# A change to a kernel

A Trainium2 kernel in raw Bass. Each change is traced through the code before it is run; then its result is given, and at the end why.

## The inputs

From the reference program:

~~~python
D_MODEL = 1024
BATCH = 1
SEQ = 1024
DEPTH = 2
DEC_BATCH = 8
DEC_SEQ = 8
PAST_LEN = 8192
PAGE_SIZE = 128
N_EVEN = (DEPTH + 1) // 2
N_ODD = DEPTH // 2
HEAD_DIM = 64
SB_HEADS = 8
SB_WIDTH = SB_HEADS * HEAD_DIM
SB_BLOCK = 128
SSM_WIDTH = D_MODEL // 2
SSM_GROUP = 16
SSM_GROUPS = SSM_WIDTH // SSM_GROUP
SSM_STATE = 64
DIL_PATTERNS = ((128, 1), (512, 4), (2048, 16))
DIL_HEADS = 4
DIL_WIDTH = DIL_HEADS * HEAD_DIM
DIL_BLOCK = 128
ML_HEADS = 4
ML_HEAD_DIM = 128
ML_WIDTH = ML_HEADS * ML_HEAD_DIM
ML_CHUNK = 64
D_FF = 4 * D_MODEL
ROPE_THETA = 10000.0
LN_EPS = 1e-5
DN_ALPHA = (2 * DEPTH) ** 0.25
DN_BETA = (8 * DEPTH) ** -0.25
EVEN_IN = 3 * SB_WIDTH + SSM_WIDTH
EVEN_OUT = SB_WIDTH + SSM_WIDTH
ODD_IN = 3 * len(DIL_PATTERNS) * DIL_WIDTH + 4 * ML_WIDTH + 2 * ML_HEADS
ODD_OUT = DIL_WIDTH + ML_WIDTH
kernel_name = "hybrid_sb_s5_dilated_mlstm_step"
~~~

The reference program's inputs, by name, type and shape:

~~~text
x_prompt: float32 [1, 1024, 1024]
x_sample: float32 [8, 8, 1024]
cache_sb_kv: float32 [1, 640, 128, 2, 8, 64]
state_ssm: float32 [1, 8, 2, 32, 64]
cache_dil0_kv: float32 [1, 8, 128, 2, 4, 64]
cache_dil1_kv: float32 [1, 8, 512, 2, 4, 64]
cache_dil2_kv: float32 [1, 8, 2048, 2, 4, 64]
state_mlstm_c: float32 [1, 8, 4, 128, 128]
state_mlstm_n: float32 [1, 8, 4, 128]
state_mlstm_m: float32 [1, 8, 4]
page_table: int32 [8, 64]
w_in_even: float32 [1, 1024, 2048]
w_out_even: float32 [1, 1024, 1024]
sb_bias: float32 [1, 8]
ssm_lambda_re: float32 [1, 32, 64]
ssm_lambda_im: float32 [1, 32, 64]
ssm_log_dt: float32 [1, 32]
ssm_b_re: float32 [1, 32, 64, 16]
ssm_b_im: float32 [1, 32, 64, 16]
ssm_c_re: float32 [1, 32, 16, 64]
ssm_c_im: float32 [1, 32, 16, 64]
ssm_d: float32 [1, 32, 16]
ssm_w_glu: float32 [1, 512, 512]
w_in_odd: float32 [1, 1024, 4360]
w_out_odd: float32 [1, 768, 1024]
mlstm_b_if: float32 [1, 2, 4]
ln_mix_g: float32 [2, 1024]
ln_mix_b: float32 [2, 1024]
ln_ffn_g: float32 [2, 1024]
ln_ffn_b: float32 [2, 1024]
ffn_w1: float32 [2, 1024, 4096]
ffn_w2: float32 [2, 4096, 1024]
~~~

## The kernel

This version passes the check below. Parts that the changes do not touch are left out, as marked.

~~~python
from contextlib import ExitStack
import numpy as np
import concourse.bass as bass
import concourse.mybir as mybir
F32 = mybir.dt.float32
I32 = mybir.dt.int32
F32R = mybir.dt.float32r
ALU = mybir.AluOpType
ACT = mybir.ActivationFunctionType
AX = mybir.AxisListType
P = 128
SEQ = 1024
DB, DS = 8, 8
NSMP = DB * DS
NT = SEQ + NSMP
# ... lines 16 to 31 left out
class Kernel:
    def __init__(self, nc, io, ctx):
        self.nc, self.io, self.ctx = nc, io, ctx
# ... lines 35 to 42 left out
    def new_xT(self, name, ctx):
        self.xT_at = next_left(self.nc)
        self.xT = ctx.enter_context(self.nc.sbuf_tensor(name, [P, KD, NT], F32))
    def high_xT(self, name):
        return self.nc.alloc_sbuf_tensor_at(name, [P, KD, NT], F32R, offset=self.xT_at)
    def sem(self, name):
        self.sems.append(self.nc.alloc_semaphore(name))
        return self.sems[-1]
    def late_sem(self, name, value):
        sem = self.nc.alloc_semaphore(name)
        self.late.append((sem, value))
        return sem
    def next_stage(self):
        self.nc.clear_and_free_semaphores(self.sems)
        self.sems = []
        self.nc.all_engine_barrier()
class HighWeights:
    def __init__(self, raw_at, first, second):
        self.raw_at, self.pieces = raw_at, (first, second)
    def part(self, k):
# ... lines 63 to 65 left out
    def __init__(self, K, name, shape, source, side="right", at=None):
        self.K, self.source, self.ctx = K, source, ExitStack()
# ... lines 68 to 79 left out
def load_exp_and_ln(nc):
    nc.scalar.add_instruction(mybir.InstLoadActFuncSet(name=nc.get_next_instruction_name(), act_func_set_id=EXP_AND_LN,
                                                       engine=mybir.EngineType.Activation, ins=[], outs=[]))
class Chain:
    def __init__(self, eng, sem, base=0):
        self.eng, self.sem, self.n, self.base = eng, sem, 0, base
    def __call__(self, ins):
        self.n += 1
        ins.then_inc(self.sem, 1)
        self.eng.wait_ge(self.sem, self.base + self.n)
# ... lines 90 to 93 left out
def turn_and_project(K, T, xH, xL, qT_at, uT_at, I, space):
    nc, io = K.nc, K.io
    w_in = io["w_in_even"][0].rearrange("(k p) n -> p k n", p=P)
    RING, PIECES, NB = 4, 4, 6
    PK = KD // PIECES
    with ExitStack() as ctx:
        sb = lambda name, shape, dt=F32: ctx.enter_context(nc.sbuf_tensor("pe_" + name, shape, dt))
        at = lambda name, offset, dt: nc.alloc_sbuf_tensor_at("pe_" + name, [P, KD, HALF], dt, offset=offset)
# ... lines 102 to 178 left out
        with nc.Block() as block:
            @block.sync
            def _(sp):
# ... lines 182 to 189 left out
                def store(t, kind):
                    r = rows_of(t)
                    rows = (io["sb_kv_prompt"][0, 0, t * P:(t + 1) * P] if t < TT - 1
# ... lines 193 to 294 left out
        self.K = K
# ... lines 296 to 307 left out
        io = self.K.io
        sp.dma_start(self.table[:, :], io["page_table"].rearrange("b n -> (b n)").rearrange("(a n) -> a n", a=1)).then_inc(self.table_loaded, 16)
        for c, b, at, src in row_blocks():
# ... lines 311 to 315 left out
        for c, b, at, src in row_blocks():
# ... lines 317 to 342 left out
def stick_both(K, T, I, factors):
    nc, io = K.nc, K.io
    blocks = prompt_blocks()
    NB, NU, CH = len(blocks), 2 * len(blocks), PIECE * P
    with ExitStack() as ctx:
        sb = lambda name, shape, dt=F32: ctx.enter_context(nc.sbuf_tensor("ss_" + name, shape, dt))
        more = sb("kv", [P, LOOSE, 4, 2 * HW])
        I.kv = [K.x[:, 0:4, :], K.x[:, 4:8, :]] + [more[:, i] for i in range(LOOSE)]
# ... lines 351 to 360 left out
        pair = om[:, 0, :]
# ... lines 362 to 371 left out
        S = {n: K.sem("ss_" + n) for n in (
            "set", "qbd", "zn", "dve", "wn", "wnt", "wntc", "pvn", "newacc", "k_turned", "logits",
            "share", "kept", "summed", "weights", "w_turned", "wT_ready", "pv_done", "om", "sel", "out", "znc", "nkept", "nsh")}
# ... lines 375 to 793 left out
class SpaceInputs:
    def __init__(self, K, ctx):
        self.K = K
# ... lines 797 to 799 left out
        self.loaded = K.nc.alloc_semaphore("s5i_ld")
    LOADS = 7
    def load(self, sp):
        io, ld = self.K.io, self.loaded
        flat = lambda n: io[n][0].rearrange("g p -> (g p)").rearrange("(j p) -> p j", p=P)
        with self.K.nc.allow_non_contiguous_dma(reason="small"):
# ... lines 806 to 815 left out
        self.K, self.I = K, I
# ... lines 817 to 829 left out
        io = self.K.io
        with self.K.nc.allow_non_contiguous_dma(reason="small"):
# ... lines 832 to 873 left out
        a.activation(m8, lrdt, ACT.Exp, scale=float(LC)).then_inc(self.mag_set, 1)
# ... lines 875 to 974 left out
def state_space(K, T, I, F):
    nc, io = K.nc, K.io
    uT = T["uT"]
    K.sems.extend([I.loaded, F.c_loaded, F.h0_loaded])
    with ExitStack() as ctx:
# ... lines 980 to 998 left out
        W = LC * SJ * SC
# ... lines 1000 to 1002 left out
        G = [g.rearrange("p (r n) -> p r n", r=2) for g in (work[:, 0, 0:2 * QUARTER * NCH],
                                                            cpad[:, :, :, :].rearrange("p r j c -> p (r j c)"))]
# ... lines 1005 to 1007 left out
        S = {n: K.sem("s5_" + n) for n in ("padz", "kz", "caz", "own",
                                           "cturn", "cS", "hturn", "h0", "wturn", "bT", "kd", "KT", "xd", "xc", "cat", "ca",
                                           "tapped", "rin", "pin", "scan", "pback", "Hset", "Hn", "yd", "yc", "lastr", "fin", "fturn", "osem", "sto")}
# ... lines 1011 to 1253 left out
    nc, io = K.nc, K.io
# ... lines 1255 to 1316 left out
def project_and_norm(K, tag, weights, kt, residual, gain, bias, high_part, low, ahead, given=None, high_w=None):
    nc, io = K.nc, K.io
# ... lines 1319 to 1332 left out
        centred, scaled, normed, turned, high, split = (K.sem(f"{tag}_{n}") for n in ("cen", "scl", "nrm", "trn", "high", "low"))
# ... lines 1334 to 1517 left out
def feed_forward(K, tag, layer, xH, xL, first_w1, gain, bias, rows, behind=None):
    nc, io = K.nc, K.io
# ... lines 1520 to 1890 left out
WINDOWS = ((128, 1), (512, 4), (2048, 16))
DILH = 4
# ... lines 1893 to 1900 left out
    r, at = t * P // (SEQ // step), t * P % (SEQ // step)
    return slice(at * step + r, (at + P - 1) * step + r + 1, step)
class FirstGroup:
    def __init__(self, K, G, weights, ahead):
        self.K, self.G, self.weights, self.ahead = K, G, weights, ahead
# ... lines 1906 to 1920 left out
        K, G, nc = self.K, self.G, self.K.nc
        at = lambda name, shape, offset, dt=F32: nc.alloc_sbuf_tensor_at("dp_" + name, shape, dt, offset=offset)
# ... lines 1923 to 1946 left out
        G = self.G
        self.ahead.start(sp)
        for t, (part, dst) in self.stores.items():
# ... lines 1950 to 1990 left out
    def low_pieces(self, v, ks):
        for k in ks:
            v.wait_ge(self.w_high, k + 1)
            v.tensor_tensor(self.wl[:, k, :], self.w[:, k, :], self.wh[:, k, :].bitcast(F32), ALU.subtract).then_inc(self.w_split, 1)
# ... lines 1995 to 1997 left out
    def low_values(self, v):
        v.wait_ge(self.v_high, 1)
        v.tensor_tensor(self.wvl[:, :, :], self.wv[:, :, :], self.wvh[:, :, :].bitcast(F32), ALU.subtract).then_inc(self.v_split, 1)
    def low_tile(self, v, t):
        r = rows_of(t)
        v.wait_ge(self.x_high, t + 1)
        v.tensor_tensor(self.xl[t % 2][:, :, 0:r], self.given(t), self.xh[t % 2][:, :, 0:r].bitcast(F32), ALU.subtract).then_inc(self.x_split, 1)
# ... lines 2005 to 2047 left out
        G = self.G
# ... lines 2049 to 2058 left out
def dilated_both(K, G, g, weights, ahead):
    nc, io = K.nc, K.io
# ... lines 2061 to 2066 left out
    before = [tile_tokens(g - 1, t).start >= tile_step(g - 1) for t in range(NTL)]
    with ExitStack() as ctx:
# ... lines 2069 to 2087 left out
        ld, qk_done, v_done, products, rotated, v_copied, turned, copied, v_stored, q_kept = (
            K.sem(tag + n) for n in ("ld", "qk", "v", "ab", "rot", "vc", "trn", "cp", "vs", "qkp"))
        mask_ld, logits, z_ready, m_ready, exps, probs, lse_ready, w_turned, pT_ready, out_done, o_copied, l_turned, l_copied, dv, lg = (
            K.sem(tag + n) for n in ("mld", "lgt", "z", "m", "e", "p", "lse", "t", "pT", "o", "oc", "lt", "lc", "dv", "lg"))
# ... lines 2092 to 2109 left out
        with nc.Block() as block:
            @block.sync
            def _(sp):
                sp.dma_start(wv[:, :, :], w_in[:, :, 2 * DW:3 * DW]).then_inc(v_loaded, 16)
                sp.dma_start(rope[:, :, :, :], io["c_rope"][g]).then_inc(ld, 16)
# ... lines 2115 to 2117 left out
                for t in range(TT):
                    for part, dst in stores(t):
                        sp.wait_ge(rotated, t + 1)
                        sp.dma_start(dst[:, 0, :], qk[part, t % 2, DW:2 * DW]).then_inc(k_stored[t % 2], 16)
                        sp.wait_ge(v_copied, t + 1)
                        sp.dma_start(dst[:, 1, :], vd[part, t, :] if t < TT - 1 else vds[:, :]).then_inc(v_stored, 16)
# ... lines 2124 to 2208 left out
            def _(v):
# ... lines 2210 to 2220 left out
                def centre(u):
# ... lines 2222 to 2231 left out
                    v.sem_inc(m_ready, 1)
# ... lines 2233 to 2244 left out
                def low_tile(t):
                    r = rows_of(t)
                    v.wait_ge(x_high, t + 1)
                    v.tensor_tensor(xl[t % 2][:, :, 0:r], given(t), xh[t % 2][:, :, 0:r].bitcast(F32), ALU.subtract).then_inc(x_split, 1)
                low_tile(0)
                for k in range(KD):
                    v.wait_ge(w_high, k + 1)
                    v.tensor_tensor(wl[:, k, :], w[:, k, :], wh[:, k, :].bitcast(F32), ALU.subtract).then_inc(w_split, 1)
                for k in range(KD):
                    v.wait_ge(v_high, k + 1)
                    v.tensor_tensor(wvl[:, k, :], wv[:, k, :], wvh[k].bitcast(F32), ALU.subtract).then_inc(v_split, 1)
                v.wait_ge(mask_ld, 16)
                v.wait_ge(ld, 16)
# ... lines 2258 to 2284 left out
            def _(a):
# ... lines 2286 to 2300 left out
                def logarithm(u):
                    a.wait_ge(probs, u + 1)
                    a.activation(l[:, u % 2, :], l[:, u % 2, :], ACT.Ln).then_inc(lg, 1)
# ... lines 2304 to 2348 left out
        mm = pe.matmul(bank[:, 0:nn], w[:, k, at:at + P], xT[:, k, n0:n0 + nn], start=(k == 0), stop=(k == KD - 1))
    return mm
DECAYED = 3 + 1 + 3 + 1 + 2 + 3
def last_prompt_and_rows(K, G, weights, next_weights, first_keys):
    nc, io = K.nc, K.io
# ... lines 2354 to 2360 left out
    with ExitStack() as ctx:
# ... lines 2362 to 2365 left out
        m, sums, rl, lse = (sb(n, [P, ZN, DILH]) for n in ("m", "sums", "rl", "lse"))
# ... lines 2367 to 2369 left out
        mask_ld, logits, z_ready, m_ready, exps, probs, lse_ready, w_turned, pT_ready, out_done, o_copied, l_turned, l_copied, own, lg = (
            K.sem(tag + n) for n in ("mld", "lgt", "z", "m", "e", "p", "lse", "t", "pT", "o", "oc", "lt", "lc", "dv", "lg"))
        at = [K.x_at]
# ... lines 2373 to 2378 left out
        gs, before, end_m, ends, one, m_out, wo = (row(n, [MH, NSMP]) for n in ("gs", "bf", "em", "ends", "one", "mo", "wo"))
        R = row("R", [P, NT])
        ld, pe_s, dv, ac, st, zeroed = (K.sem("mr_" + n) for n in ("ld", "pe", "dv", "ac", "st", "zero"))
# ... lines 2382 to 2387 left out
        with nc.Block() as block:
            @block.sync
            def _(sp):
                sp.dma_start(mask[:, :], io["c_bandmask"][1]).then_inc(mask_ld, 16)
                sp.wait_ge(zeroed, 1)
                for a in range(2):
                    col = MC0 + 3 * MW + a * MH
                    sp.dma_start(wif[:, :, 32 * a:32 * a + MH], w_in[:, :, col:col + MH]).then_inc(ld, 16)
                with nc.allow_non_contiguous_dma(reason="a few elements"):
                    sp.dma_start(bif[:, :], io["mlstm_b_if"][0].rearrange("a h -> h a"), allow_slow_non_contiguous=True).then_inc(ld, 16)
                    sp.dma_start(before[:, NCK:NE], io["state_mlstm_m"][0].rearrange("b h -> h b"), allow_slow_non_contiguous=True).then_inc(ld, 16)
                    sp.dma_start(reset[:, :], io["c_reset"]).then_inc(ld, 16)
                    sp.dma_start(selh[:, :, :], io["c_selh"]).then_inc(ld, 16)
# ... lines 2401 to 2403 left out
                    sp.dma_start(io["mlstm_m_prompt"][0].rearrange("b h -> h b"), m_out[:, NCK - 1:NCK], allow_slow_non_contiguous=True).then_inc(ld, 16)
                    sp.dma_start(io["mlstm_m_sample"][0].rearrange("b h -> h b"), m_out[:, NCK:NE], allow_slow_non_contiguous=True).then_inc(ld, 16)
                    sp.dma_start(G["Mrow_kept"], Mrow[:, 0:SEQ]).then_inc(ld, 16)
                sp.wait_ge(ld, 16 * 9)
            @block.tensor
            def _(pe):
# ... lines 2410 to 2441 left out
                def gates():
                    pe.wait_ge(ld, 96)
# ... lines 2444 to 2448 left out
                def keys(j):
                    if j == 0:
                        pe.wait_ge(weights.ready, 16)
                    if j == 2:
                        pe.wait_ge(dv, dv_at["decayed"])
                    if j >= 1:
                        pe.wait_ge(keys_kept, j if j < 2 else j - 1)
                    keys_of_third(pe, key_bank(j), weights.w, P * (j // 3), K.xT, j % 3).then_inc(keys_done, 1)
# ... lines 2457 to 2481 left out
            def _(v):
                mine, step = Chain(v, own), Chain(v, dv)
                def centre(u):
# ... lines 2485 to 2494 left out
                    v.sem_inc(m_ready, 1)
# ... lines 2496 to 2506 left out
                def forget():
                    v.wait_ge(ld, 96)
# ... lines 2509 to 2528 left out
                def ends_of_chunks():
# ... lines 2530 to 2533 left out
                    v.sem_inc(st, 1)
# ... lines 2535 to 2568 left out
            def _(a):
# ... lines 2570 to 2576 left out
                def softplus():
                    a.wait_ge(dv, dv_at["capped"])
                    a.activation(l[:, :], l[:, :], ACT.Exp).then_inc(ac, 1)
                    a.wait_ge(ac, 1)
                    a.activation(l[:, :], l[:, :], ACT.Ln, bias=one[:, 0:1]).then_inc(ac, 1)
                def row_exponents():
                    a.wait_ge(dv, dv_at["rows"])
                    a.activation(R[0:MH, :], g_[:, :], ACT.Copy).then_inc(ac, 1)
                    a.activation(R[32:32 + MH, :], x[:, :], ACT.Exp).then_inc(ac, 1)
                    a.activation(R[64:64 + MH, :], l[:, :], ACT.Exp, scale=-1.0).then_inc(ac, 1)
                    a.activation(R[96:96 + MH, :], d0[:, :], ACT.Exp).then_inc(ac, 1)
                    a.activation(wo[:, 0:NE], wo[:, 0:NE], ACT.Exp).then_inc(ac, 1)
# ... lines 2589 to 2592 left out
                for t in range(NTL + 3):
# ... lines 2594 to 2604 left out
                    if 1 <= t <= NTL:
                        a.wait_ge(probs, t)
                        a.activation(sums[:, (t - 1) % ZN, :], sums[:, (t - 1) % ZN, :], ACT.Ln).then_inc(lg, 1)
# ... lines 2608 to 2622 left out
def dilated_combine(K, tag, oT, lse, cT, slices, beside=None):
    nc, io = K.nc, K.io
    ntok = cT.shape[2]
    with ExitStack() as ctx:
# ... lines 2627 to 2630 left out
        ld, dv, e_, wr, br, us, centred, summed, logs, normed = (
            K.sem(tag + n) for n in ("ld", "dv", "e", "wr", "br", "us", "cen", "sum", "log", "nrm"))
# ... lines 2633 to 2638 left out
        with nc.Block() as block:
# ... lines 2640 to 2644 left out
            def _(sp):
                if beside:
                    w_next.start(sp)
                for g in range(3):
                    sp.dma_start(sel[32 * g:32 * g + DILH, :, :], io["c_selpair"]).then_inc(ld, 16)
            @block.vector
            def _(v):
                step = Chain(v, dv)
                def centre(s):
# ... lines 2654 to 2656 left out
                    for g in range(3):
                        v.tensor_tensor(lse[g][:, n], lse[g][:, n], mx[:, n], ALU.subtract).then_inc(centred, 1)
# ... lines 2659 to 2663 left out
                def normalise(s):
                    n = tokens(s)
                    v.wait_ge(logs, s + 1)
                    for g in range(3):
                        v.tensor_tensor(lse[g][:, n], lse[g][:, n], mx[:, n], ALU.subtract).then_inc(normed, 1)
# ... lines 2669 to 2674 left out
                for i, (pair, n0, nn) in enumerate(units):
                    v.wait_ge(br, i + 1)
# ... lines 2677 to 2682 left out
                    v.sem_inc(us, 1)
            @block.scalar
            def _(a):
# ... lines 2686 to 2690 left out
                for s in range(NS):
                    for g in range(3):
                        a.wait_ge(centred, 3 * s + g + 1)
                        a.activation(ex[g][:, tokens(s)], lse[g][:, tokens(s)], ACT.Exp).then_inc(e_, 1)
                if beside:
                    keep_keys(0)
                for s in range(NS):
                    a.wait_ge(summed, s + 1)
                    a.activation(mx[:, tokens(s)], mx[:, tokens(s)], ACT.Ln).then_inc(logs, 1)
                if beside:
                    keep_keys(1)
                for s in range(NS):
                    for g in range(3):
                        a.wait_ge(normed, 3 * s + g + 1)
                        a.activation(w[32 * g:32 * g + DILH, tokens(s)], lse[g][:, tokens(s)], ACT.Exp).then_inc(wr, 1)
# ... lines 2706 to 2709 left out
            def _(pe):
                def keys(j):
# ... lines 2712 to 2715 left out
                    keys_of_third(pe, key_b[j % 2], w_keys.w, P * (j // 3), K.xT, j % 3).then_inc(keys_done, 1)
# ... lines 2717 to 2719 left out
                pe.wait_ge(ld, 48)
                for i, (pair, n0, nn) in enumerate(units):
                    if i >= 2:
                        pe.wait_ge(us, i - 1)
                    for g in range(3):
                        rows = slice(32 * g, 32 * g + DILH)
                        pe.wait_ge(wr, 3 * (i // 2) + g + 1)
                        mm = pe.matmul(banks[3 * (i % 2) + g][:, 0:nn], sel[rows, pair, :], w[rows, n0:n0 + nn], start=True, stop=True)
                    mm.then_inc(br, 1)
# ... lines 2729 to 2736 left out
def mlstm_project(K, G, first_slab):
    nc, io = K.nc, K.io
# ... lines 2739 to 2764 left out
    rows = [io[f"cache_dil{g}_kv"][0].rearrange("b (n r) s h d -> b n r s (h d)", r=WINDOWS[g][1]) for g in groups]
# ... lines 2766 to 2769 left out
    with ExitStack() as ctx:
# ... lines 2771 to 2783 left out
        pn, on = sb("pn", [NSMP, DILH, NSMP]), sb("on", [P, 2, NSMP])
# ... lines 2785 to 2801 left out
        q_out, mask_ld, mult, red, pv = (K.sem("mp_" + n) for n in ("qo", "mk", "mu", "red", "pv"))
        k_ld, q_ld = ([K.sem(f"mp_{n}{i}") for i in range(SETS)] for n in ("kl", "ql"))
        v_ld = [K.sem(f"mp_vl{i}") for i in range(2)]
        raw, centred, exps, scaled, logs, lse_set, turned, l_turned, probs, lse_out, new_out, new_kept, fin, dv = (
            K.sem("mp_" + n) for n in ("raw", "cen", "exp", "scl", "log", "lse", "trn", "ltr", "prb", "lo", "no", "nk", "fin", "dv"))
# ... lines 2807 to 2815 left out
        with nc.Block() as block:
            @block.sync
            def _(sp):
                def keys(n):
# ... lines 2820 to 2823 left out
                    sp.dma_start(kc[n % SETS][:, 0:c * DW].rearrange("p (c e) -> p c e", c=c), rows[g][b, :, 0:c, 0, :]).then_inc(k_ld[n % SETS], 16)
# ... lines 2825 to 2860 left out
            def _(pe):
# ... lines 2862 to 2926 left out
                def collect(g):
# ... lines 2928 to 2933 left out
                    for half in range(2):
                        for pair in range(2):
                            mm = pe.matmul(oT_b[:, pair, QUAD * half:QUAD * (half + 1)], om[:, half, pair * P:(pair + 1) * P], gather[:, :],
# ... lines 2937 to 2952 left out
            def _(a):
                load_exp_and_ln(nc)
                def copy(i):
# ... lines 2956 to 2962 left out
                    elif kind == "v":
                        a.activation(ve[0:r, f, 2 * half:2 * half + 2, 0:MD], b[0:r, 0:MSLAB].rearrange("p (h d) -> p h d", h=2),
                                     ACT.Copy).then_inc(copied, 1)
                    elif kind == "kn":
# ... lines 2967 to 2972 left out
                def exponents(g):
                    a.wait_ge(centred, g + 1)
                    for h in range(DILH):
                        ins = a.activation(z[:, h, :], z[:, h, :], ACT.Exp, accum_out=l[:, h:h + 1])
                    ins.then_inc(exps, 1)
                    a.wait_ge(scaled, g + 1)
                    a.activation(l[:, :], l[:, :], ACT.Ln).then_inc(logs, 1)
# ... lines 2980 to 2996 left out
                def keep_sums(g):
                    a.wait_ge(l_turned, g + 1)
                    a.activation(G["lseTs"][g][:, :], l_b, ACT.Copy).then_inc(lse_out, 1)
# ... lines 3000 to 3004 left out
                def load_near():
                    a.dma_start(vc[:, 1, :].rearrange("p (b e) -> p b e", b=DB), rows[0][:, :, 0, 1, :].rearrange("b n e -> n b e")).then_inc(v_ld[1], 16)
                def load_pair(pair):
                    c = per_class[1]
                    for i in range(2):
                        dst = vc[:, pair % 2, i * c * DW:(i + 1) * c * DW].rearrange("p (c e) -> p c e", c=c)
                        a.dma_start(dst, rows[1][2 * pair + i, :, 0:c, 1, :]).then_inc(v_ld[pair % 2], 16)
                def load_far(b):
                    a.dma_start(vc[:, b % 2, :].rearrange("p (c e) -> p c e", c=DS), rows[2][b, :, 0:DS, 1, :]).then_inc(v_ld[b % 2], 16)
                def load_behind(n):
# ... lines 3015 to 3017 left out
                    elif n in (5, 6):
                        load_pair(n - 3)
                    elif n in (7, 8):
# ... lines 3021 to 3044 left out
            def _(v):
                step = Chain(v, dv)
# ... lines 3047 to 3054 left out
                def centre(g):
# ... lines 3056 to 3064 left out
                    v.tensor_tensor(z[:, :, :], z[:, :, :], wide(m[:, :], NK), ALU.subtract).then_inc(centred, 1)
# ... lines 3066 to 3082 left out
                def finish(g):
                    v.wait_ge(gathered, g + 1)
                    v.wait_ge(new_kept, g + 1)
                    v.tensor_tensor(G["oTs"][g][:, :, :], on[:, :, :], oT_b, ALU.add).then_inc(fin, 1)
# ... lines 3087 to 3103 left out
def mlstm_states(K, G, ahead):
    nc, io = K.nc, K.io
# ... lines 3106 to 3108 left out
    W, L, RING = MD + 1, TT - 1, 4
# ... lines 3110 to 3115 left out
    with ExitStack() as ctx:
# ... lines 3117 to 3123 left out
        rows = lambda name, shape: ctx.enter_context(nc.sbuf_tensor("ms_" + name, shape, F32))
        sCT = rows("CT", [P, 2, DB, W])
        craw = nc.alloc_sbuf_tensor_at("ms_craw", [P, 2, DB, P], F32, offset=K.xT_at + 4 * 6 * NT)
        scs = nc.alloc_sbuf_tensor_at("ms_cs", [P, 2, DB, P], F32, offset=G["rows_at"])
        nraw, nT, nTo = rows("nraw", [DB * MH, P]), rows("nT", [P, DB, MH]), rows("nTo", [P, DB, MH])
# ... lines 3129 to 3134 stand in the diff
        su_b = [bank(f"ms_u{i}", [P, 3, W]) for i in range(2)]
        ss_b = sn_b[0:NSMP, 0:2 * NSMP].rearrange("p (a k) -> p a k", a=2)
        sv_b = sn_b[0:NSMP, 2 * NSMP:2 * NSMP + 2 * W].rearrange("p (a k) -> p a k", a=2)
        sh_b = sn_b[:, 2 * NSMP + 2 * W:3 * NSMP + 2 * W]
        nTo_b = sn_b[0:DB * MH, 2 * NSMP:2 * NSMP + P]
        ld, sc, ex, er, pr, nd, hr, ht, hc, kwr, ud, cu, dv, fin, c_done, c0 = (
            K.sem("mc_" + n) for n in ("ld", "sc", "ex", "er", "pr", "nd", "hr", "ht", "hc", "kw", "ud", "cu", "dv", "fin", "cd", "c0"))
        sto = K.late_sem("mc_sto", 48)
        n_scaled, masked, dil_kept, m_ld = K.sem("mc_nsc"), K.sem("mc_masked"), K.sem("mc_dk"), [K.sem(f"mc_m{c}") for c in range(RING)]
        s_ld, tin, cin, s_sc, ms_, s_ex, s_pr, s_nd, ur, s_hr, s_ht, s_hc, pre, to, co, s_sto, nin, kr, pd = (
            K.sem("ms_" + n) for n in ("ld", "tin", "cin", "sc", "ms", "ex", "pr", "nd", "ur", "hr", "ht", "hc", "pre",
# ... lines 3146 to 3151 stand in the diff
                def running(c):
                    if c >= RING:
                        sp.wait_ge(ex, MH * (c - RING + 1))
# ... lines 3155 to 3158 left out
                    sp.dma_start(craw[:, h % 2], io["state_mlstm_c"][0, :, h].rearrange("b v k -> v b k")).then_inc(cl[h % 2], 16)
                def keep(h):
                    sp.wait_ge(co, 2 * (h + 1))
# ... lines 3162 to 3167 stand in the diff
                sp.dma_start(bmask[:, :], io["c_bmask"]).then_inc(s_ld, 16)
                running(1)
                state(0)
# ... lines 3171 to 3173 left out
                sp.wait_ge(dil_kept, 1)
# ... lines 3175 to 3190 left out
            def _(pe):
                def scores(u):
                    c, h = units[u]
                    t = slice(c * P, (c + 1) * P)
# ... lines 3195 to 3197 left out
                def values(u):
                    c, h = units[u]
                    t = slice(c * P, (c + 1) * P)
# ... lines 3201 to 3218 left out
                def sample_scores(h):
# ... lines 3220 to 3225 left out
                    pe.matmul(ss_b[:, 0, :], mkT[:, h, SEQ:NT], mqT[:, h, SEQ:NT], start=True, stop=True)
                    pe.matmul(ss_b[:, 1, :], selh[:, h, 0:NSMP], Mrow[:, SEQ:NT], start=True, stop=True).then_inc(s_sc, 1)
# ... lines 3228 to 3244 left out
                def new_states(h, i):
# ... lines 3246 to 3252 left out
                    for b in range(b0, b1):
                        mm = pe.matmul(su_b[i % 2][:, b - b0, :], kwm[:, b, :], ve[0:NSMP, L, h, :], start=True, stop=True)
# ... lines 3255 to 3258 left out
                def state_out(h, q):
                    if q == 1:
                        pe.wait_ge(co, 2 * h + 1)
                    else:
                        pe.wait_ge(ur, 3 * h + 3)
# ... lines 3264 to 3269 stand in the diff
                    if 1 <= s <= NU:
                        values(s - 1)
# ... lines 3272 to 3277 left out
                    for q in range(2):
                        if sample_at(s, 9 + q) is not None:
                            state_out(sample_at(s, 9 + q), q)
                        if sample_at(s, 3 + q) is not None:
# ... lines 3282 to 3288 stand in the diff
                        sample_turn(sample_at(s, 7))
                pe.wait_ge(cu, NU)
# ... lines 3291 to 3299 left out
            def _(p):
# ... lines 3301 to 3314 left out
                    p.tensor_tensor(kwm[:, :, :], kn[0:NSMP, L, h * MD:(h + 1) * MD].unsqueeze(1).to_broadcast([NSMP, DB, P]),
                                    wsm[:, :].unsqueeze(2).to_broadcast([NSMP, DB, P]), ALU.mult).then_inc(kr, 1)
# ... lines 3317 to 3323 stand in the diff
                for u in range(2, NU):
# ... lines 3325 to 3330 stand in the diff
                        place_keys(sample_at(u, 4))
                p.wait_ge(dil_kept, 1)
                p.wait_ge(masked, NCK)
# ... lines 3334 to 3339 stand in the diff
                    v.wait_ge(sc, u + 1)
                    if u >= 2:
                        v.wait_ge(nd, u - 1)
# ... lines 3343 to 3384 left out
                def add_states(h, i):
                    b0, b1 = GROUPS[i]
                    v.wait_ge(pd, 3 * h + i + 1)
                    v.tensor_tensor(sCT[:, h % 2, b0:b1, :], sCT[:, h % 2, b0:b1, :], su_b[i % 2][:, 0:b1 - b0, :], ALU.add).then_inc(ur, 1)
# ... lines 3389 to 3391 left out
                for s in range(STEPS):
# ... lines 3393 to 3400 left out
                    if sample_at(s, 1) is not None:
                        sample_exponents(sample_at(s, 1))
                    if sample_at(s, 3) is not None:
# ... lines 3404 to 3409 stand in the diff
                v.wait_ge(nk, MH)
                v.sem_inc(nTd, 1)
                v.wait_ge(c_done, 2)
# ... lines 3413 to 3415 left out
            def _(a):
# ... lines 3417 to 3424 left out
                def sample_exponents(h):
                    a.wait_ge(ms_, h + 1)
                    a.activation(se[:, :], se[:, :], ACT.Exp, bias=cols[0:NSMP, L, 0, h:h + 1], scale=-1.0).then_inc(s_ex, 1)
                def keep_sample(h):
                    a.wait_ge(s_ht, h + 1)
                    a.activation(K.xT[:, 2 + h, SEQ:NT], sh_b[:, 0:NSMP], ACT.Copy).then_inc(s_hc, 1)
                def state_out(h, q):
# ... lines 3432 to 3438 stand in the diff
                        a.wait_ge(masked, c + 1)
                        if s >= 2:
                            a.wait_ge(pr, s - 1)
                        a.activation(e[:, s % 2, :], Mall[:, c % RING, h, :], ACT.Exp, bias=cols[:, c, 0, h:h + 1], scale=-1.0).then_inc(ex, 1)
# ... lines 3443 to 3458 left out
                    if 1 <= s <= NU:
                        u = s - 1
                        c, h = units[u]
                        a.wait_ge(nd, u + 1)
# ... lines 3463 to 3468 stand in the diff
                        a.wait_ge(ht, u + 1)
                        a.activation(K.xT[:, 2 + h, c * P:(c + 1) * P], h_b[:, :], ACT.Copy).then_inc(hc, 1)
                a.wait_ge(nin, 2)
                a.activation(sns[:, :], nTo_b, ACT.Copy).then_inc(s_sto, 1)
def program(nc, io):
    with ExitStack() as ctx:
        K = Kernel(nc, io, ctx)
        with ExitStack() as even:
            uT = even.enter_context(nc.sbuf_tensor("uT", [P, 4, NT], F32, side="right"))
# ... lines 3478 to 3481 left out
            with ExitStack() as attn:
                T = {"uT": uT}
                T["kT"] = attn.enter_context(nc.sbuf_tensor("kT", [P, 4, NT], F32, side="right"))
                T["v"] = attn.enter_context(nc.sbuf_tensor("v_sb", [P, TT, 512], F32, side="right"))
                with ExitStack() as split:
                    T["qT"] = split.enter_context(nc.sbuf_tensor("qT", [P, 4, NT], F32, side="right"))
# ... lines 3488 to 3496 left out
                K.next_stage()
# ... lines 3498 to 3505 left out
            high, low = K.high_xT("xH0"), ffn.enter_context(nc.sbuf_tensor("xL0", [P, KD, NT], F32R))
            w1 = first_w1(K, 0)
            with nc.sbuf_tensor("po0_wh1", [P, 4, D], F32R) as second:
# ... lines 3509 to 3513 left out
        G = {"dead_at": dead_at, "top_at": top, "qs_at": top - 3 * 4 * DW}
        for i, (name, shape) in enumerate((("qs", [NSMP, DW]), ("qks", [P, 4, NSMP]), ("vds", [NSMP, DW]))):
            G[name] = [nc.alloc_sbuf_tensor_at(f"{name}{g}", shape, F32, offset=top - (3 * i + g + 1) * 4 * DW) for g in range(3)]
        kept_bytes, group_bytes = 4 * (NT + TT * 4 * MH + MH * NE), 4 * KD * 2 * DW
# ... lines 3518 to 3530 left out
        K.next_stage()
        odd = ctx.enter_context(ExitStack())
        each = lambda name, shape: [odd.enter_context(nc.sbuf_tensor(f"{name}{g}", shape, F32, side="right")) for g in range(3)]
        odd.enter_context(nc.sbuf_tensor("sample_rows", [P, 9 * DW], F32, side="right"))
        G["oTs"], G["lseTs"] = each("oTs", [P, 2, NSMP]), each("lseTs", [DILH, NSMP])
        G["loose_at"] = [G["qs_at"], G["qs_at"] - 3 * 4 * DW] + [nc._sbuf_addr_for_side("right") + i * 4 * DW for i in range(2)]
        kept, kept_at = ctx.enter_context(ExitStack()), next_left(nc)
        G["Mrow"], G["cols"], G["wold"] = (kept.enter_context(nc.sbuf_tensor(n, shape, F32)) for n, shape in (
            ("Mrow", [MH, NT]), ("cols", [P, TT, 4, MH]), ("wold", [P, MH, NE])))
        G["Mrow_kept"] = nc.dram_tensor("Mrow_kept", (MH, SEQ), F32, kind="Internal").ap()
        with ExitStack() as dil:
# ... lines 3542 to 3556 left out
            K.next_stage()
            dilated_both(K, G, 2, weights[2], None)
            K.next_stage()
# ... lines 3560 to 3563 left out
            G["cT"] = odd.enter_context(nc.sbuf_tensor("cT", [P, 2, NT], F32, side="right"))
# ... lines 3565 to 3568 left out
            first_keys = sb("mk01", [P, 2, NT])
            G["mqT"] = nc.alloc_sbuf_tensor_at("mqT", [P, MH, NT], F32, offset=K.x_at)
            G["mkT"] = nc.alloc_sbuf_tensor_at("mkT", [P, MH, NT], F32, offset=K.x_at + 4 * MH * NT)
            last_prompt_and_rows(K, G, weights, third_keys, first_keys)
            K.next_stage()
            last_keys = Ahead(K, "mp_w0k", [P, KD, MSLAB], w_keys[:, :, MSLAB:2 * MSLAB], at=w_at)
            dilated_combine(K, "dc_", G["oT"], G["lseT"], G["cT"][:, :, 0:SEQ], [(0, 512), (512, 512)],
                            (G["mkT"], first_keys, third_keys, last_keys))
            third_keys.close()
        with ExitStack() as ml:
# ... lines 3579 to 3581 left out
            G["kn"] = sb("kn", [P, TT, MW])
            G["og_at"] = next_left(nc)
            G["og"] = sb("og", [P, TT, MW])
# ... lines 3585 to 3592 stand in the diff
            mlstm_states(K, G, weights)
        kept.close()
        K.next_stage()
        high, low = K.high_xT("xH1"), layer.enter_context(nc.sbuf_tensor("xL1", [P, KD, NT], F32R))
# ... lines 3597 to 3606 left out
class FirstChunk(Ahead):
# ... lines 3608 to 3622 left out
    def set_low(self, v):
        v.wait_ge(self.high_set, 1)
        v.tensor_tensor(self.low[:, :, :].rearrange("p k n -> p (k n)"), self.w[:, :],
                        self.high[:, :, :].rearrange("p k n -> p (k n)").bitcast(F32), ALU.subtract).then_inc(self.low_set, 1)
def first_w1(K, layer):
    return FirstChunk(K, layer)
def group_weights(K, g, at=None):
# ... lines 3630 to 3647 left out
def constants():
# ... lines 3649 to 3661 left out
    for g, (_, dil) in enumerate(WINDOWS):
# ... lines 3663 to 3665 left out
        pos[:SEQ], pos[SEQ:NT] = order, PAST + np.arange(NSMP) % DS
# ... lines 3667 to 3679 left out
    reset = np.ones((MH, NT), np.float32)
# ... lines 3681 to 3689 left out
    c["c_selpair"] = (heads[:, None, None] == (2 * np.arange(2)[:, None] + np.arange(P)[None, :] // HD)[None]).astype(np.float32)
# ... lines 3691 to 3697 left out
    arrays, io = {}, {}
# ... lines 3699 to 3701 left out
        io[name] = nc.dram_tensor(f"in_{name}", a.shape, _mybir.dt.from_np(a.dtype), kind="ExternalInput").ap()
    for name, a in constants().items():
        arrays[name] = a
        io[name] = nc.dram_tensor(name, a.shape, _mybir.dt.from_np(a.dtype), kind="ExternalInput").ap()
    for name, shape in _OUTS:
        io[name] = nc.dram_tensor(f"out_{name}", shape, _mybir.dt.float32, kind="ExternalOutput").ap()
# ... lines 3708 to 3710 left out
~~~

## The check

Each version is built for the chip and then run in the instruction-level simulator with its race detector on. The run must end, and the outputs must be finite and agree with the reference within bounds. A version can fail by a data race, a semaphore race, a deadlock, NaN or inf, wrong values, a read of memory that it has not written, or a refusal by the build. The simulator fills memory that was never written with NaN and refuses most reads of bytes that still belong to an earlier tile.

## Change 1, to the kernel above

~~~diff
--- before.py
+++ after.py
@@ -3129,6 +3129,11 @@
         selh, smask, bmask = rows("selh", [MH, MH, P]), rows("mask", [NSMP, NSMP]), rows("bmask", [NSMP, DB])
         qm, kwm, wsm = rows("qm", [P, DB, NSMP]), rows("kwm", [NSMP, DB, P]), rows("wsm", [NSMP, DB])
         se, spT, shg, snm, sden = rows("e", [NSMP, NSMP]), rows("pT", [NSMP, NSMP]), rows("hg", [NSMP, P]), rows("nm", [NSMP, W]), rows("den", [NSMP, 2])
+        oTs, lseTs, cTs = G["oTs"], G["lseTs"], G["cT"][:, :, SEQ:NT]
+        dmx, dsel, dt_ = rows("dmx", [DILH, NSMP]), rows("dsel", [DILH, 2, P]), rows("dt", [P, NSMP])
+        dex, dw = ([rows(f"{n}{g}", [DILH, NSMP]) for g in range(3)] for n in ("de", "dw"))
+        d_ld, d_dv, d_cen, d_e, d_sum, d_log, d_nrm, d_wr, d_br, d_us = (
+            K.sem("dd_" + n) for n in ("ld", "dv", "cen", "e", "sum", "log", "nrm", "wr", "br", "us"))
         bank = lambda name, shape: ctx.enter_context(nc.psum_tensor(name, shape, F32))
         s_b, n_b, u_b, h_b = bank("mc_s", [P, MH, P]), bank("mc_n", [P, 2, W]), bank("mc_u", [P, W]), bank("mc_h", [P, P])
         t_b, sn_b = bank("ms_t", [P, 4, P]), bank("ms_sn", [P, 512])
@@ -3146,6 +3151,8 @@
                                        "to", "co", "sto", "nin", "kr", "pd"))
         qz, wsr, nTr, nk, nTd = (K.sem("ms_" + n) for n in ("qz", "wsr", "nTr", "nk", "nTd"))
         cl, st = [K.sem("ms_cl0"), K.sem("ms_cl1")], [K.late_sem(f"ms_st{i}", 32) for i in range(2)]
+        spread = su_b[0][:, :, :].rearrange("p a b -> p (a b)")
+        share_at = lambda pair, g: spread[:, (3 * pair + g) * NSMP:(3 * pair + g + 1) * NSMP]
         with nc.Block() as block:
             @block.sync
             def _(sp):
@@ -3162,6 +3169,7 @@
                     sp.dma_start(io["mlstm_c_sample"][0, :, h].rearrange("b v k -> v b k"), scs[:, h % 2]).then_inc(st[h % 2], 16)
                 sp.dma_start(mask[:, :], io["c_mlmask"]).then_inc(ld, 16)
                 running(0)
+                sp.dma_start(dsel[:, :, :], io["c_selpair"]).then_inc(d_ld, 16)
                 sp.dma_start(nraw[:, :], io["state_mlstm_n"][0].rearrange("b h k -> (b h) k")).then_inc(s_ld, 16)
                 sp.dma_start(selh[:, :, :], io["c_selh"]).then_inc(s_ld, 16)
                 sp.dma_start(smask[:, :], io["c_mlmask_s"]).then_inc(s_ld, 16)
@@ -3264,6 +3272,13 @@
                     for b in range(4):
                         mm = pe.transpose(t_b[:, b, :], sCT[:, h % 2, 4 * q + b, 0:MD], K.ident[:, :])
                     mm.then_inc(to, 1)
+                def spread_shares():
+                    pe.wait_ge(d_ld, 16)
+                    pe.wait_ge(d_wr, 3)
+                    for pair in range(2):
+                        for g in range(3):
+                            mm = pe.matmul(share_at(pair, g), dsel[:, pair, :], dw[g][:, :], start=True, stop=True)
+                    mm.then_inc(d_br, 1)
                 for s in range(STEPS):
                     if s < NU:
                         scores(s)
@@ -3282,7 +3297,11 @@
                             state_in(sample_at(s, 3 + q), q)
                     if sample_at(s, 5) is not None:
                         sample_values(sample_at(s, 5))
+                    if s == 4:
+                        spread_shares()
                     if sample_at(s, 6) is not None:
+                        if s == 6:
+                            pe.wait_ge(d_us, 2)
                         new_states(sample_at(s, 6), 0)
                         new_states(sample_at(s, 6), 1)
                     if sample_at(s, 7) is not None:
@@ -3317,7 +3336,6 @@
                 p.memset(qm[:, :, :].rearrange("p a b -> p (a b)"), 0.0).then_inc(qz, 1)
                 p.wait_ge(ld, 16)
                 add_mask(0)
-                p.tensor_copy(K.xT[:, 0:2, :], G["cT"][:, :, :]).then_inc(dil_kept, 1)
                 add_mask(1)
                 p.wait_ge(qz, 1)
                 p.wait_ge(s_ld, 64)
@@ -3325,6 +3343,9 @@
                     c, h = units[u]
                     if h == 1 and 2 <= c + 1 < NCK:
                         add_mask(c + 1)
+                    if u == 6:
+                        p.wait_ge(d_us, 2)
+                        p.tensor_copy(K.xT[:, 0:2, :], G["cT"][:, :, :]).then_inc(dil_kept, 1)
                     if sample_at(u, 2) is not None:
                         place_queries(sample_at(u, 2))
                     if sample_at(u, 4) is not None:
@@ -3334,6 +3355,28 @@
             @block.vector
             def _(v):
                 step = Chain(v, dv)
+                dstep = Chain(v, d_dv)
+                def dilated_maximum():
+                    dstep(v.tensor_tensor(dmx[:, :], lseTs[0][:, :], lseTs[1][:, :], ALU.max))
+                    dstep(v.tensor_tensor(dmx[:, :], dmx[:, :], lseTs[2][:, :], ALU.max))
+                    for g in range(3):
+                        v.tensor_tensor(lseTs[g][:, :], lseTs[g][:, :], dmx[:, :], ALU.subtract).then_inc(d_cen, 1)
+                def dilated_sum():
+                    v.wait_ge(d_e, 3)
+                    dstep(v.tensor_tensor(dmx[:, :], dex[0][:, :], dex[1][:, :], ALU.add))
+                    v.tensor_tensor(dmx[:, :], dmx[:, :], dex[2][:, :], ALU.add).then_inc(d_sum, 1)
+                def dilated_shares():
+                    v.wait_ge(d_log, 1)
+                    for g in range(3):
+                        v.tensor_tensor(lseTs[g][:, :], lseTs[g][:, :], dmx[:, :], ALU.subtract).then_inc(d_nrm, 1)
+                def dilated_outputs(pair):
+                    v.wait_ge(d_br, 1)
+                    c = cTs[:, pair, :]
+                    dstep(v.tensor_tensor(c, oTs[0][:, pair, :], share_at(pair, 0), ALU.mult))
+                    for g in (1, 2):
+                        dstep(v.tensor_tensor(dt_[:, :], oTs[g][:, pair, :], share_at(pair, g), ALU.mult))
+                        dstep(v.tensor_tensor(c, c, dt_[:, :], ALU.add))
+                    v.sem_inc(d_us, 1)
                 v.memset(CT[:, :, :].rearrange("p a b -> p (a b)"), 0.0).then_inc(c0, 1)
                 def weights(u):
                     v.wait_ge(ex, u + 1)
@@ -3404,6 +3447,15 @@
                         sample_weights(sample_at(s, 3))
                     if sample_at(s, 6) is not None:
                         sample_outputs(sample_at(s, 6))
+                    if s == 0:
+                        dilated_maximum()
+                    elif s == 2:
+                        dilated_sum()
+                    elif s == 3:
+                        dilated_shares()
+                    elif s == 5:
+                        dilated_outputs(0)
+                        dilated_outputs(1)
                     if sample_at(s, 7) is not None:
                         decay(sample_at(s, 7))
                         add_states(sample_at(s, 7), 0)
@@ -3432,7 +3484,10 @@
                     if h >= 2 and q == 0:
                         a.wait_ge(st[h % 2], 16 * (h // 2))
                     a.wait_ge(to, 2 * h + q + 1)
+                    if h == 0 and q == 0:
+                        a.wait_ge(d_us, 2)
                     a.activation(scs[:, h % 2, 4 * q:4 * q + 4, :], t_b[:, :, :], ACT.Copy).then_inc(co, 1)
+                load_exp_and_ln(nc)
                 for s in range(STEPS):
                     if s < NU:
                         c, h = units[s]
@@ -3463,6 +3518,17 @@
                         if u >= 2:
                             a.wait_ge(hr, u - 1)
                         a.activation(nm[:, u % 2, :], n_b[:, 1, :], ACT.Copy, scale=cols[:, c, 1, h:h + 1]).then_inc(n_scaled, 1)
+                    if s == 1:
+                        for g in range(3):
+                            a.wait_ge(d_cen, g + 1)
+                            a.activation(dex[g][:, :], lseTs[g][:, :], ACT.Exp).then_inc(d_e, 1)
+                    elif s == 2:
+                        a.wait_ge(d_sum, 1)
+                        a.activation(dmx[:, :], dmx[:, :], ACT.Ln).then_inc(d_log, 1)
+                    elif s == 3:
+                        for g in range(3):
+                            a.wait_ge(d_nrm, g + 1)
+                            a.activation(dw[g][:, :], lseTs[g][:, :], ACT.Exp).then_inc(d_wr, 1)
                     if 3 <= s < NU + 3:
                         u = s - 3
                         c, h = units[u]
@@ -3585,8 +3651,6 @@
             mlstm_project(K, G, last_keys)
             last_keys.close()
             weights.close()
-            K.next_stage()
-            dilated_combine(K, "dd_", G["oTs"], G["lseTs"], G["cT"][:, :, SEQ:NT], [(0, NSMP)])
             po1_at = (right - 4 * 6 * D) // 32 * 32
             weights = Ahead(K, "po1_w", [P, 6, D], io["w_out_odd"][0].rearrange("(k p) n -> p k n", p=P), at=po1_at)
             G["rows_at"] = right
~~~

### Trace

**1. Diff, hunk by hunk.**
- 3129: new SBUF rows `dmx`, `dsel`, `dt_`, `dex[0..2]`, `dw[0..2]`; aliases `oTs`, `lseTs`, `cTs`; ten `dd_` semaphores.
- 3146: `spread` and `share_at`, views of PSUM tile `su_b[0]`.
- 3162: sync queue loads `dsel`, incrementing `d_ld`.
- 3264 and 3282: PE gets `spread_shares` at s=4, and a wait on `d_us` at s=6 before `new_states`.
- 3317 and 3325: the GpSimd copy of `G["cT"]` into `K.xT[:, 0:2]` moves from the prologue to u=6, behind `d_us`.
- 3334 and 3404: VectorE gets the dilated pieces at s=0, 2, 3, 5.
- 3432 and 3463: ScalarE gets a `d_us` wait in `state_out(0, 0)`, a table load, and Exp/Ln/Exp at s=1, 2, 3.
- 3585: `K.next_stage()` and `dilated_combine(K, "dd_", ...)` go.

**2. Shapes and operands.** `su_b[0]` is `[P, 3, W]` with `W = MD + 1` = 129, so 387 floats. The last `share_at(1, 2)` is columns 320 to 384, inside the tile and inside one 2 KiB bank. Each matmul has `dsel[:, pair, :]` = [4, 128] and `dw[g]` = [4, 64], both from partition 0, with output [128, 64]. `dilated_outputs` has one PSUM input (`share_at`) and one SBUF input (`oTs`), which is allowed; the output is SBUF. GpSimd touches only `K.xT` and `cT`, both SBUF. Legal.

**3. Do six `start=True` matmuls in one bank destroy one another?** The Trainium skill's PSUM page says the first-matmul flag clears written bits over the bank, not data. Each of the six is a complete single-matmul sum over disjoint columns and nothing accumulates later, so all six results stay.

**4. VectorE/ScalarE chain.**
- s=0: `dmx` is built through two `dstep` calls, each waited. Three subtracts increment `d_cen` to 3.
- ScalarE s=1: `a.wait_ge(d_cen, g + 1)`, then Exp into `dex[g]`, `d_e` to 3.
- VectorE s=2: `v.wait_ge(d_e, 3)` implies all three subtracts finished reading `dmx`, so overwriting `dmx` is ordered. The first add is chained; the second raises `d_sum`.
- ScalarE s=2: `a.wait_ge(d_sum, 1)`, Ln in place on `dmx`, `d_log`.
- VectorE s=3: `v.wait_ge(d_log, 1)` orders `dmx`; the rewritten `lseTs[g]` was last read by ScalarE before `d_e` 3. `d_nrm` to 3.
- ScalarE s=3: Exp into `dw[g]`, `d_wr` to 3.

This is the log-sum-exp normalisation of the function whose call is removed: maximum, centre, exp, sum, log, subtract, exp. Every semaphore has one incrementing engine and only rises, so no wait can be met by a stray increment. Ln and Exp both lie in the set loaded by `load_exp_and_ln(nc)`; the skill's ScalarE page says Copy is filler in every set.

**5. PE and the outputs.** At s=4, `pe.wait_ge(d_ld, 16)` covers the one `dsel` DMA and `pe.wait_ge(d_wr, 3)` covers `dw`. The last matmul raises `d_br`; the skill's TensorE page says matmuls complete in program order. VectorE at s=5 waits `d_br`. For each pair, `c`, then `dt_`, then `c` again pass through `dstep`, so `dt_` reuse is chained. `v.sem_inc(d_us, 1)` follows a waited step, so it stands for completion. Final `d_us` is 2.

**6. Is `su_b[0]` reused too early?** `new_states(sample_at(s, 6), 0)` writes it, and at s=6 PE waits `d_us` 2 first. `sample_at` is left out; the h=0 hand-over at s=6 is implied by the offset 6 and by the guard. Taken so, the reuse is ordered by that wait.

**7. Can the new waits form a cycle?** ScalarE s=1 sits after the `n_scaled` copy, needing `nd` 1 from PE `values(0)` at s=1, which needs VectorE step 0. VectorE s=2 needs ScalarE s=1. ScalarE s=2 needs VectorE s=2, whose earlier work needs `ex` 3, issued at the top of ScalarE s=2. ScalarE s=3 needs VectorE s=3; PE s=4 needs ScalarE s=3; VectorE s=5 needs PE s=4. Every printed edge goes to an earlier step or an earlier place in the same step. `state_out(0, 0)` on ScalarE first runs behind PE's s=9, long after VectorE s=5.

**8. GpSimd at u=6.** It waits `d_us` 2, which needs VectorE and ScalarE through step 5. Units 4 to 7 have c=1, so ScalarE needs `masked` 2, given by the prologue's `add_mask(0)` and `add_mask(1)`. At u=5 (c=1, h=1) GpSimd runs `add_mask(2)`, which needs the chunk loaded by `running(2)`. On the sync queue `sp.wait_ge(dil_kept, 1)` now lasts until u=6. Is `running(2)` before that wait? Printed before it: `running(0)`, `running(1)`, `state(0)`, then three lines left out. If `running(2)` came after, sync would wait for GpSimd and GpSimd for sync. `running` blocks only for `c >= RING` = 4, so prefetching chunks 2 and 3 ahead of the wait is natural and fits in three lines, but they are not printed. `running(4)` is first needed by `add_mask(4)` at u=13, after the release.

**9. Memory that was dead before and is live now.** `oTs` and `lseTs` are now read inside the stage, while `scs` lies at `G["rows_at"]`. Its writer is `state_out`; its first call now has `a.wait_ge(d_us, 2)` before the activation, so an overlay on them is ordered. The output-weight prefetch starts on sync, behind `dil_kept` as far as the printed order suggests; that semaphore follows `d_us` 2 and the cT copy. `craw` lies in chunks 6 and 7 of `K.xT`, away from chunks 0 and 1 written by the moved copy and from `2 + h`.

**10. Removed stage boundary.** With `K.next_stage()` gone, what separates `mlstm_project` from `mlstm_states`? `lseTs` written there is read at s=0, and `oTs` at s=5. In the earlier code no printed boundary stood between `dilated_combine` and `mlstm_states` either. `next_stage` itself clears semaphores before its barrier, which is sensible only if leaving the Block already joins the engines. The semaphores of `mlstm_project` stay allocated together with the new ones; the printed names come to roughly a hundred. Their names differ (`mp_` against `mc_`, `ms_`, `dd_`). The Block's exit code is not printed, so this is likely rather than proved.

**11. Space.** Additions per partition: 256 + 1024 + 256 + 3·256 + 3·256 = 3072 bytes. The total of the stage cannot be formed from the printed lines.

**12. Weighing.** No fault follows from the printed lines: the arithmetic matches, each new buffer is written before its first read, and both overlays (`su_b[0]`, `scs`) have a wait. The riskiest new access is PE's rewrite of `su_b[0]` at s=6, closed by `pe.wait_ge(d_us, 2)`. The residual risks are the unprinted place of `running(2)` against the later `dil_kept`, which would deadlock, and the dropped stage boundary. The forecast is that the version passes.

Verdict before the run: it passes the check (chance of passing: 73 in 100).

### Result

The version passed the check. It also gave the right result on a Trainium2 chip.

## Why change 1 passed

A near version failed with a data race:

~~~text
PsumBankConflict: PSUM bank conflict (core 0): PE WRITE(ms_u0) and the earlier PE WRITE(ms_u0) both use PSUM bank 6, partitions 0-31, and nothing orders them: the earlier instruction is PE instruction #15680 and engine PE is only synchronized with PE instructions through #15670. PSUM collision: two Tensor Engine matmuls from different row tiles (stationary operands at SBUF partitions 0 and 32, tiling mode 32x128) write the same PSUM bank quadrant (partitions 0-127 and 0-127) without ordering. The PE array runs different row tiles of one tiling mode concurrently; on trn2 this is NRT error 1004 (PSUM_COLLISION) at 4 or more fp32 columns per matmul and silently wrong sums at 1-2 columns.
[cut]
~~~

From that version to this one:

~~~diff
--- before.py
+++ after.py
@@ -3131,6 +3131,6 @@
         se, spT, shg, snm, sden = rows("e", [NSMP, NSMP]), rows("pT", [NSMP, NSMP]), rows("hg", [NSMP, P]), rows("nm", [NSMP, W]), rows("den", [NSMP, 2])
         oTs, lseTs, cTs = G["oTs"], G["lseTs"], G["cT"][:, :, SEQ:NT]
-        dmx, dsel, dt_ = rows("dmx", [DILH, NSMP]), rows("dsel", [P, 2, P]), rows("dt", [P, NSMP])
-        dex, dw = [rows(f"de{g}", [DILH, NSMP]) for g in range(3)], rows("dw", [P, NSMP])
+        dmx, dsel, dt_ = rows("dmx", [DILH, NSMP]), rows("dsel", [DILH, 2, P]), rows("dt", [P, NSMP])
+        dex, dw = ([rows(f"{n}{g}", [DILH, NSMP]) for g in range(3)] for n in ("de", "dw"))
         d_ld, d_dv, d_cen, d_e, d_sum, d_log, d_nrm, d_wr, d_br, d_us = (
             K.sem("dd_" + n) for n in ("ld", "dv", "cen", "e", "sum", "log", "nrm", "wr", "br", "us"))
@@ -3170,6 +3170,5 @@
                 sp.dma_start(mask[:, :], io["c_mlmask"]).then_inc(ld, 16)
                 running(0)
-                for g in range(3):
-                    sp.dma_start(dsel[32 * g:32 * g + DILH, :, :], io["c_selpair"]).then_inc(d_ld, 16)
+                sp.dma_start(dsel[:, :, :], io["c_selpair"]).then_inc(d_ld, 16)
                 sp.dma_start(nraw[:, :], io["state_mlstm_n"][0].rearrange("b h k -> (b h) k")).then_inc(s_ld, 16)
                 sp.dma_start(selh[:, :, :], io["c_selh"]).then_inc(s_ld, 16)
@@ -3275,10 +3274,9 @@
                     mm.then_inc(to, 1)
                 def spread_shares():
-                    pe.wait_ge(d_ld, 48)
+                    pe.wait_ge(d_ld, 16)
                     pe.wait_ge(d_wr, 3)
                     for pair in range(2):
                         for g in range(3):
-                            part = slice(32 * g, 32 * g + DILH)
-                            mm = pe.matmul(share_at(pair, g), dsel[part, pair, :], dw[part, :], start=True, stop=True)
+                            mm = pe.matmul(share_at(pair, g), dsel[:, pair, :], dw[g][:, :], start=True, stop=True)
                     mm.then_inc(d_br, 1)
                 for s in range(STEPS):
@@ -3531,5 +3529,5 @@
                         for g in range(3):
                             a.wait_ge(d_nrm, g + 1)
-                            a.activation(dw[32 * g:32 * g + DILH, :], lseTs[g][:, :], ACT.Exp).then_inc(d_wr, 1)
+                            a.activation(dw[g][:, :], lseTs[g][:, :], ACT.Exp).then_inc(d_wr, 1)
                     if 3 <= s < NU + 3:
                         u = s - 3
~~~

The easiest place to break is `spread_shares`: six matmuls with no wait between them, all writing `su_b[0]`, one PSUM bank, across all partitions. In this version each takes `dsel[:, pair, :]` and `dw[g][:, :]`, and every `dw[g]` is its own `[DILH, NSMP]` tensor, so all operands start at partition 0. All six matmuls use the same row tile, and `d_br` on the last one serves for all.

The near version kept one `[P, ...]` `dsel` and `dw` and sliced them by `part = slice(32 * g, 32 * g + DILH)`. Consecutive matmuls then sat in row tiles 0, 32 and 64. The message names the first such pair: stationary operands at partitions 0 and 32, both writing `ms_u0` in bank 6.

The deciding rule stands both in the message and in the Trainium skill's PSUM page: different row tiles may not write one bank at the same time, and software must order them. The function `dilated_combine`, whose `"dd_"` call was removed, also used rows `32 * g`, but wrote `banks[3 * (i % 2) + g]`, a separate bank for each g. Packing the six results into one bank gave up that protection; starting every operand at partition 0 replaces it.

The trace in hindsight. The forecast was right, but the trace never tested the deciding risk. Step 2 recorded the saving fact, "both from partition 0", only for operand legality. Step 3 asked about one bank, but only about written bits, not row tiles. Step 12 named the rewrite of `su_b[0]` at s=6 as riskiest; the near run shows the six matmuls themselves were. Steps 6, 8 and 10 rested on left-out lines or a guess: `sample_at`, the place of `running(2)`, and what leaving the Block does. The pass settles for this build the doubt in step 8 about a deadlock and, for the simulator's race detector, the dropped boundary in step 10. Recounted, step 11's addition is 3072 bytes.

To carry over. When matmul results that had separate PSUM banks are packed into one bank, check the start partition of each matmul's SBUF operands: different row tiles of one tiling mode writing the same bank quadrant need ordering, while operands of the same height all starting at partition 0 share one row tile.
